# A change to a kernel

A Trainium2 kernel in raw Bass. Each change is traced through the code before it is run; then its result is given, and at the end why.

## The inputs

From the reference program:

~~~python
D_MODEL = 1024
BATCH = 1
SEQ = 512
DEPTH = 1
PLE_DIM = 256
HEAD_DIM = 64
FOX_HEADS = 8
SB_HEADS = 8
FOX_WIDTH = FOX_HEADS * HEAD_DIM
SB_WIDTH = SB_HEADS * HEAD_DIM
D_FF = 2816
Q_BLOCK = 128
EPS = 1e-6
FORGET_BIAS_INIT = 2.0
IN_SIZES = (FOX_WIDTH, FOX_WIDTH, FOX_WIDTH, FOX_HEADS, SB_WIDTH, SB_WIDTH, SB_WIDTH, D_MODEL, D_MODEL)
IN_WIDTH = 3 * FOX_WIDTH + FOX_HEADS + 3 * SB_WIDTH + 2 * D_MODEL
HY_WIDTH = 512
HY_ORDER = 2
SHORT_CONV = 3
FILTER_EMB = 33
FILTER_HIDDEN = 64
DECAY_TARGET = 1e-2
FAST_DECAY = 0.3
SLOW_DECAY = 1.5
MIN_DECAY = math.log(DECAY_TARGET) / SLOW_DECAY
MAX_DECAY = math.log(DECAY_TARGET) / FAST_DECAY
MLA_HEADS = 8
QK_NOPE = 64
QK_ROPE = 32
QK_DIM = QK_NOPE + QK_ROPE
V_DIM = 64
Q_LORA = 384
KV_LORA = 256
ATTN_WIDTH = MLA_HEADS * V_DIM
ROPE_THETA = 10000.0
IN_COLS = 4 * HY_WIDTH + Q_LORA + KV_LORA + QK_ROPE + ATTN_WIDTH + 2 * D_MODEL
_drawn_inputs = setup_inputs
def setup_inputs(seed=0):
    out = dict(first_inputs(seed))
    for name, value in second_inputs(seed + 1).items():
        if name != "x":
            out[name + "_2"] = value
    return out
def setup_inputs(seed=0):
    import zlib
    import numpy as np
    out = dict(_drawn_inputs(seed))
    spreads = {}
    factors = {'ffn1_norm': 2.677,
     'forget_bias': 33.728,
     'q_norm': 7.198,
     'k_norm': 7.061,
     'ffn2_norm': 3.365,
     'ple_norm': 26.434,
     'g_norm_2': 8.0,
     'b_gate_2': 21.549,
     'b_short_2': 8.0,
     'b_f1_2': 8.0,
     'freq_1_2': 8.0,
     'b_f2_2': 8.0,
     'freq_2_2': 8.0,
     'hy_bias_2': 3.904,
     'g_cq_2': 64.0,
     'w_uq_2': 2.817,
     'g_ckv_2': 64.0,
     'g_qn_2': 64.0,
     'g_kn_2': 64.0}
    for name, (base, spread) in spreads.items():
        noise = np.random.default_rng([zlib.crc32(name.encode()), seed]).standard_normal(out[name].shape)
        drawn = base * np.exp(spread * noise) if base else spread * noise
        out[name] = __import__('jax').numpy.asarray(drawn.astype(out[name].dtype))
    for name, factor in factors.items():
        out[name] = (out[name] * factor).astype(out[name].dtype)
    return out
~~~

## The kernel

This version passes the check below. Parts that the changes do not touch are left out, as marked.

~~~python
from contextlib import ExitStack
import math
import numpy as np
import concourse.bass as bass
from concourse import mybir
F32 = mybir.dt.float32
F32R = mybir.dt.float32r
ACT = mybir.ActivationFunctionType
ALU = mybir.AluOpType
AXX = mybir.AxisListType.X
P = 128
D = 1024
T = 512
DT = D // P
TT = T // P
DFF = 2816
FH = DFF // P // 2
HEADS = 8
HD = 64
# ... lines 20 to 24 left out
QKD = 96
WIDTH = {"k": 1024, "d": FH * P, "p": 10 * P, "q": 5 * P}
# ... lines 27 to 33 stand in the diff
    ("ffn2_down1", 8, "d"), ("ple", 8, "p"), ("spectra1_rest", 3, "k"),
    ("mla_cq", 3, "k"), ("mla_ckv", 2, "k"), ("mla_kr", 1, "k"), ("mla_z", 3, "k"),
# ... lines 36 to 39 left out
BASE, RUNS = {}, []
# ... lines 41 to 43 left out
    BASE[_name] = _u
# ... lines 45 to 63 left out
AREA_COLS = 1280
def build(nc, wk, wd, wp, wq, x_in, p_in, vec_in, constf_in, constr_in, rope_in, decay_in, pos_in,
          wf1_in, wf2_in, wf3_in, hyb_in, out, hidden_dram, spec_dram, x_dram):
    ctx = ExitStack()
    def sem(name):
        return ctx.enter_context(nc.semaphore(name))
    with ctx:
        def keep(name, shape, dt=F32):
            return ctx.enter_context(nc.sbuf_tensor(name, shape, dt))
        h_hi = keep("h_hi", [P, DT, T], F32R)
        h_lo = keep("h_lo", [P, DT, T], F32R)
# ... lines 75 to 77 left out
        arena0 = nc.sbuf_base - 109 * 1024
        xT = keep("xT", [P, DT, T])
        raw = [keep(f"raw{s}", [P, FH * P]) for s in range(2)]
        vec = keep("vec", [P, VEC_COLS])
        constf = keep("constf", [P, 4, P])
        constr = keep("constr", [P, 5, P], F32R)
        zsilu = nc.alloc_sbuf_tensor_at("zsilu", [P, T], F32, offset=nc.sbuf_base - 5 * P * 4)[:, :]
        scratch = keep("scratch", [P, 6 * T])
        forgets = nc.alloc_sbuf_tensor_at("forgets", [P, T], F32R, offset=nc.sbuf_base - 6 * T * 4)
        sumsq, square, std, rstd, *stage32 = (scratch[:, i * T:(i + 1) * T] for i in range(6))
        small = keep("small", [P, 96])
        psum = ctx.enter_context(nc.psum_tensor("psum", [P, 8 * 512], F32))
        ident, block_ones, ones, before = (constf[:, i, :] for i in range(4))
        ident_r, neg_tri, neg_ones, mask_qk, mask_kq = (constr[:, i, :] for i in range(5))
        head_sq = [square, sumsq]
        first_square = [square, std]
        def at(kib, name, shape, dt=F32):
            return nc.alloc_sbuf_tensor_at(name, shape, dt, offset=arena0 + int(kib * 1024))
# ... lines 96 to 102 left out
        ya_hi = at(0, "ya_hi", [P, 4, T], F32R)
        ya_lo = at(8, "ya_lo", [P, 4, T], F32R)
        yb_hi = at(16, "yb_hi", [P, 4, T], F32R)
        yb_lo = at(24, "yb_lo", [P, 4, T], F32R)
        prob_odd = at(16, "prob_odd", [P, TT, T])
        fk_lo = at(24, "fk_lo", [P, HEADS, T], F32R)
        fq_both = at(40, "fq_both", [P, HEADS, T], F32R)
        fq_hi = at(56, "fq_hi", [P, HEADS, T], F32R)
        fk_hi = at(72, "fk_hi", [P, HEADS, T], F32R)
        v32 = at(88, "v32", [P, TT, T])
        prob = at(96, "prob", [P, TT, T])
        probT = [at(104 + 2 * i, f"probT{i}", [P, T]) for i in range(2)]
        sq_hi = at(32, "sq_hi", [P, HEADS, T], F32R)
        sq_lo = at(48, "sq_lo", [P, HEADS, T], F32R)
        sk_both = at(64, "sk_both", [P, HEADS, T], F32R)
        v32s = at(80, "v32s", [P, TT, T])
# ... lines 119 to 121 left out
        weight = [at(103, "weight", [P, AREA_COLS]), scratch[:, 3 * T:3 * T + AREA_COLS]]
        merged_hi = at(32, "merged_hi", [P, DT, T], F32R)
        merged_lo = at(48, "merged_lo", [P, DT, T], F32R)
        gate = [at(64 + 4 * i, f"gate{i}", [P, 2, T]) for i in range(2)]
# ... lines 126 to 171 left out
        def bank(b, n=512):
            return psum[:, 512 * b:512 * b + n]
# ... lines 174 to 177 left out
        lo_ready = sem("lo_ready")
        unit_done = sem("unit_done")
# ... lines 180 to 213 left out
        def split_hi(act, u, k=0):
            s, w = u % 2, WIDTH[class_of[u]]
            act.wait_ge(landed[s], 16 * (u // 2 + 1) + k * 8)
            if not (isinstance(k, int) and u < 2):
                act.wait_ge(unit_done, u - 1 + k)
            act.activation(whi[s][:, 0:w], raw[s][:, 0:w], ACT.Copy).then_inc(hi_ready, 1)
        def split_hi_to(act, u):
            while next_hi[0] < min(u, UNITS):
                split_hi(act, next_hi[0])
                next_hi[0] += 1
        def products(pe, dst, terms, start=True, stop=True, **kw):
            n = len(terms)
            for i, (s_hi, s_lo, m_hi, m_lo) in enumerate(terms):
                pe.matmul(dst, s_hi, m_hi, start=start and i == 0, stop=False, **kw)
                pe.matmul(dst, s_hi, m_lo, start=False, stop=False, **kw)
                last = pe.matmul(dst, s_lo, m_hi, start=False, stop=stop and i == n - 1, **kw)
            return last
        def linear_piece(pe, dst, u, m_hi, m_lo, first, n, of):
            for c, (a, b) in enumerate(weight_chunks(u, first, n), first):
                last = products(pe, dst, [(a, b, m_hi[:, c, :], m_lo[:, c, :])], start=c == 0, stop=c == of - 1)
            if first + n == of:
                last.then_inc(unit_done, 1)
# ... lines 236 to 239 left out
        def linear(pe, dst, u, m_hi, m_lo, n, first=0, chunk_ready=None, ready_base=0, signal=True):
            for c, (a, b) in enumerate(weight_chunks(u, first, n)):
                if chunk_ready is not None:
                    pe.wait_ge(chunk_ready, ready_base + c + 1)
# ... lines 244 to 249 stand in the diff
                pe.wait_ge(chunk_ready, 2 * j + 2)
            for t, b in enumerate(banks):
# ... lines 252 to 255 left out
                last = products(pe, bank(b), terms, start=j == 0, stop=j == of - 1)
            last.then_inc(unit_done, 1)
        x_landed = [sem(f"x_landed{i}") for i in range(4)]
        x_stored = sem("x_stored")
        vec_landed = sem("vec_landed")
        const_landed = sem("const_landed")
        constr_landed = sem("constr_landed")
        constr_ready = sem("constr_ready")
        x_updated = sem("x_updated")
        squared = sem("squared")
        summed = sem("summed")
# ... lines 267 to 344 left out
        def update_loop(dve, base, banks, scale, squares, gain=None):
# ... lines 346 to 363 left out
            signals = [sem(f"ffn_{s}") for s in ("gate", "sigmoid", "silu", "scaled", "mid", "mid_hi", "mid_ready")]
# ... lines 365 to 473 left out
        other = (slice(HD, P), slice(0, HD))
        class FoxAttention:
# ... lines 476 to 481 left out
            def tensor_scores(self, pe, h):
                for t in range(TT):
# ... lines 484 to 486 left out
                    rows = slice(t * P, (t + 1) * P)
# ... lines 488 to 491 left out
            def tensor_turn(self, pe, h, s):
# ... lines 493 to 499 left out
                for t in range(s, TT):
                    last = pe.transpose(psum[:, 512 * (4 + s % 2) + t * P:512 * (4 + s % 2) + (t + 1) * P],
# ... lines 502 to 557 left out
            def copy_transpose(self, act, h, s):
# ... lines 559 to 563 left out
                src, dst = psum[:, 512 * (4 + s % 2) + a:512 * (5 + s % 2)], probT[s % 2][:, a:T]
                act.activation(dst, src, ACT.Copy).then_inc((self.copied0, self.copied1)[s % 2], 1)
            def scalar_outputs(self, act, h):
                for s in range(TT):
# ... lines 568 to 573 stand in the diff
                rows = main[h % 2]
                act.activation(ya_hi[rows, h // 2, :], bank(6)[rows, :], ACT.Copy).then_inc(self.out_hi, 1)
# ... lines 576 to 600 left out
            def vector_outputs(self, dve, h):
                rows = main[h % 2]
                dve.wait_ge(self.out_hi, h + 1)
                dve.tensor_tensor(ya_lo[rows, h // 2, :], bank(6)[rows, :],
                                  ya_hi[rows, h // 2, :].bitcast(F32), ALU.subtract).then_inc(self.out, 1)
        fox = FoxAttention()
        class FoxProjections:
            def __init__(self):
                (self.sq, self.sum, self.std, self.rstd, self.f32, self.hi, self.ready, self.cleared, self.forget,
# ... lines 610 to 619 stand in the diff
                        elif j:
                            pe.wait_ge(filters.spec, 6 if j == 1 else 8)
                        linear(pe, bank(j % 4), u, h_hi, h_lo, DT, chunk_ready=norm.ready if j == 0 else None,
                               ready_base=norm.base)
                    if j:
                        pe.wait_ge(self.sq, j)
                        if j > 2:
# ... lines 627 to 635 stand in the diff
                                    bank_ready={4: (self.std, 7), 5: (self.std, 8), 6: (self.forget, 1)} if j == 0 else {})
            def scalar(self, act):
                act.wait_ge(constr_landed, 16)
# ... lines 639 to 645 stand in the diff
                            act.wait_ge(self.sum, j - 1)
                        act.activation(head_sq[j % 2][:, :], bank(j % 4), ACT.Square).then_inc(self.sq, 1)
# ... lines 648 to 651 left out
                    if j:
# ... lines 653 to 659 left out
                        act.activation(rstd[:, :], std[:, :], ACT.Exp, scale=-0.5).then_inc(self.rstd, 1)
                        act.wait_ge(self.f32, i + 1)
# ... lines 662 to 685 stand in the diff
                any_finite = constf.rearrange("p a t -> p (a t)")
                for h in range(HEADS):
                    rows = other[h % 2]
                    row = vec[rows, VEC["head_row"] + h:VEC["head_row"] + h + 1]
                    dve.tensor_scalar(fq_hi[rows, h, :], any_finite[rows, :], 0.0, row, ALU.mult,
                                      ALU.add).then_inc(self.cleared, 1)
                dve.tensor_scalar(small[:, 31:32], col("q_norm"), HD ** -0.5, None, ALU.mult).then_inc(self.cleared, 1)
                for i in range(8):
# ... lines 694 to 696 left out
                    if i == 4:
                        dve.wait_ge(filters.stored, 64)
# ... lines 699 to 704 left out
                    for e in range(2):
                        h = 2 * (i % 4) + e
                        lo = fq_both[other[e], h, :] if i < 4 else fk_lo[main[e], h, :]
                        dve.tensor_tensor(lo, src[main[e], :], whole[main[e], h, :].bitcast(F32),
                                          ALU.subtract).then_inc(self.ready, 1)
                    for e in range(2):
                        h = 2 * (i % 4) + e
# ... lines 712 to 721 stand in the diff
                dve.memset(prob[:, 1, :], 1.0).then_inc(self.forget, 1)
# ... lines 723 to 728 stand in the diff
                for rows in (slice(32, 64), slice(96, 128)):
# ... lines 730 to 739 stand in the diff
                self.hi, self.ready, self.v = (sem(f"stick_{x}") for x in ("hi", "qk_ready", "v"))
            def tensor_unit(self, pe, j, first=0, n=DT):
                u = BASE["sb_q"] + j
                if first == 0:
                    pe.wait_ge(lo_ready, u + 1)
                    pe.wait_ge(*((fox.exped, TT * (HEADS - 1) + j + 1) if j < 4 else (self.ready, 4 * (j - 3))))
                linear_piece(pe, bank(j % 4), u, h_hi, h_lo, first, n, DT)
            def tensor(self, pe):
                for j in range(2, 8):
                    self.tensor_unit(pe, j)
                for j in range(4):
                    pe.wait_ge(fox.out, HEADS)
                    pe.wait_ge(lo_ready, BASE["sb_v"] + j + 1)
                    linear_by_token(pe, (4, 5, 6, 7), BASE["sb_v"] + j, j, 4, h_hi, h_lo,
                                    bank_ready={7: (merge1.seven_read, 9)} if j == 0 else {})
                    if j == 0:
                        pe.wait_ge(self.ready, 24)
                        stick.tensor_z(pe, 0)
            def scalar(self, act):
                for j in range(8):
# ... lines 760 to 765 stand in the diff
                                act.activation(sq_hi[rows, 2 * j + e, :], bank(j)[main[e], :], ACT.Copy,
                                               scale=HD ** -0.5).then_inc(self.hi, 1)
                        else:
                            act.activation(sk_both[main[e], 2 * (j - 4) + e, :], bank(j % 4)[main[e], :],
                                           ACT.Copy).then_inc(self.hi, 1)
                    if j == 2:
                        act.preload_act_table(ACT.Sigmoid)
                    if 2 <= j < 6:
                        merge1.scalar_sigmoid(act, 2 * j - 4)
                        merge1.scalar_sigmoid(act, 2 * j - 3)
                split_hi_to(act, BASE["sb_v"] + 3)
                stick.scalar_softplus(act, 0)
                split_hi_to(act, BASE["sb_v"] + 4)
                act.wait_ge(unit_done, BASE["sb_v"] + 4)
                for t in range(TT):
                    act.activation(v32s[:, t, :], bank(4 + t), ACT.Copy).then_inc(self.v, 1)
# ... lines 782 to 799 left out
        stickp = StickProjections()
        class StickBreaking:
            def __init__(self):
                (self.z, self.az, self.e, self.l, self.sp, self.masked, self.hi, self.ready, self.sums, self.weight,
                 self.outputs, self.out_hi, self.out) = (
                    sem(f"stick_{x}") for x in ("z", "abs", "exp", "ln", "softplus", "masked", "sp_hi", "sp_ready",
# ... lines 806 to 811 left out
            def tensor_z(self, pe, h):
                if h >= 2:
                    pe.wait_ge(self.weight, h - 1)
                for s in range(TT):
                    keys = slice(s * P, (s + 1) * P)
                    for q in (sq_hi, sq_lo):
                        last = pe.matmul(self.zone(h, s), sk_both[:, h, keys], q[:, h, s * P:T],
                                         start=s != 3 and q is sq_hi, stop=q is sq_lo, skip_group_check=True)
                last.then_inc(self.z, 1)
            def tensor_sums(self, pe, h):
                pe.wait_ge(self.ready, h + 1)
                for s in range(TT):
                    for j in range(s, TT):
                        tri = neg_tri if j == s else neg_ones
                        for sp in (sp_hi, sp_lo):
                            pe.matmul(self.zone(h, s, (j - s) * P), tri, sp[:, AREA[j]:AREA[j] + T - j * P],
                                      start=False, stop=False, skip_group_check=True)
                    last = pe.matmul(self.zone(h, s, 0, P), ident_r, mask_kq, start=False, stop=True,
                                     skip_group_check=True)
# ... lines 831 to 857 stand in the diff
                    act.preload_act_table_set("natural_log_exp_and_others")
                act.wait_ge(self.z, h + 1)
                if h >= 2:
                    act.wait_ge(self.ready, h - 1)
                act.activation(buf[:, :], self.whole(h), ACT.Abs).then_inc(self.az, 1)
                act.wait_ge(self.az, h + 1)
                act.activation(buf[:, :], buf[:, :], ACT.Exp, scale=-1.0).then_inc(self.e, 1)
                act.wait_ge(self.e, h + 1)
                act.activation(buf[:, :], buf[:, :], ACT.Ln, bias=1.0).then_inc(self.l, 1)
            def scalar_weight(self, act, h):
                act.wait_ge(self.sums, h + 1)
                if h >= 2:
                    act.wait_ge(self.outputs, h - 1)
                act.activation(weight[h % 2][:, :], self.whole(h), ACT.Exp).then_inc(self.weight, 1)
# ... lines 872 to 898 stand in the diff
                    dve.wait_ge(self.sp, h + 1)
# ... lines 900 to 905 stand in the diff
                    dve.tensor_copy(sp_hi[:, :], buf[:, :]).then_inc(self.hi, 1)
# ... lines 907 to 913 left out
        stick = StickBreaking()
        class SplitMerge:
            signals = [sem(f"merge_{x}") for x in ("gate", "part", "sum", "hi", "ready")]
            def __init__(self, n):
                self.gate, self.part, self.sum, self.hi, self.ready = SplitMerge.signals
# ... lines 919 to 930 stand in the diff
                    if p >= 2:
                        pe.wait_ge(self.part, self.parts + DT + 2 * p - 2)
                    else:
# ... lines 934 to 941 stand in the diff
                        self.wait_other(pe, p)
                    for g in range(2):
                        linear(pe, bank(side + 2 + g), u, yb_hi, yb_lo, 4, first=4 * g, signal=g == 1)
                for b in range(DT):
                    pe.wait_ge(lo_ready, self.out_base + b + 1)
                    if b < 2:
                        pe.wait_ge(self.gate, self.gates + 2 * DT - 2)
                    else:
                        pe.wait_ge(x_updated, self.x_base + b - 1)
                    linear(pe, bank(b % 2), self.out_base + b, merged_hi, merged_lo, DT,
                           chunk_ready=self.ready if b == 0 else None, ready_base=self.sums)
            def scalar(self, act):
                for p in range(4):
                    for g in range(2):
                        b = 2 * p + g
# ... lines 957 to 963 stand in the diff
                        self.load(act, p - 1)
                    split_hi_to(act, self.base + 3 * p + 5)
                self.load(act, 3)
                split_hi_to(act, self.out_base + DT)
            def load(self, act, p):
                act.wait_ge(self.sum, self.sums + 2 * p + 2)
                act.dma_start(xT[:, 2 * p:2 * p + 2, :], x_dram[:, 2 * p:2 * p + 2, :]).then_inc(x_landed[p], 16)
            def vector_merge(self, dve):
                for p in range(4):
                    dve.wait_ge(unit_done, self.base + 3 * p + 3)
                    dve.wait_ge(self.gate, self.gates + DT + 2 * p + 2)
                    for g in range(2):
                        dve.tensor_tensor(gated[:, g, :], gate[p % 2][:, g, :], bank(4 * (p % 2) + 2 + g),
                                          ALU.mult).then_inc(self.part, 1)
                    for g in range(2):
                        b = 2 * p + g
                        n = self.sums + b + 1
                        dve.wait_ge(self.part, self.parts + DT + b + 1)
                        dve.tensor_tensor(sum32[:, :], gated[:, g, :], xT[:, b, :], ALU.add).then_inc(self.sum, 1)
# ... lines 983 to 993 left out
                    update_x(dve, self.out_base + b, b, 0, b % 2, 1.0, squares, next_gain)
# ... lines 995 to 1005 stand in the diff
                    pe.wait_ge(lo_ready, u + 1)
                    pe.wait_ge(self.seven_read, b + 1)
                linear_piece(pe, bank(7), u, h_hi, h_lo, first, n, DT)
            def vector_gate(self, dve, b):
                dve.wait_ge(unit_done, BASE["gate1"] + b + 1)
                if b == 0:
                    dve.wait_ge(x_stored, 16)
                dve.tensor_copy(xT[:, b, :], bank(7)).then_inc(self.seven_read, 1)
# ... lines 1014 to 1034 stand in the diff
        norm_ffn2 = LateNorm(xT, DT, "ffn2_norm", SUMS["ffn2"], DT)
        ffn2 = FeedForward(2, norm_ffn2, XS["ffn2_0"], "ple_norm")
        class LayerEmbedding:
            def __init__(self, norm, x_base):
                self.norm, self.x_base, self.base = norm, x_base, BASE["ple"]
                self.landed, self.hi, self.p_ready, self.gate, self.sig, self.add = (
                    sem(f"ple_{x}") for x in ("landed", "p_hi", "p_ready", "gate", "sigmoid", "add"))
            def tensor(self, pe):
                def tile(b, k, first=False):
                    pe.wait_ge(lo_ready, self.base + b + 1 + k)
                    pe.wait_ge(x_updated, self.x_base + b - 1 + k)
                    linear(pe, bank(b % 2), self.base + b, h_hi, h_lo, DT, signal=False,
                           chunk_ready=self.norm.ready if first else None, ready_base=self.norm.base)
# ... lines 1048 to 1099 left out
        class LatentAttention:
# ... lines 1101 to 1113 left out
            def unit(self, h):
                return BASE["mla_qk"] + h - 2 if h >= 2 else BASE[("mla_first", "mla_second")[h]]
# ... lines 1116 to 1123 left out
            def tensor_latents(self, pe):
                u = BASE["mla_cq"]
                for j in range(6):
# ... lines 1127 to 1131 left out
                    if j == 3:
                        for c in range(3):
                            pe.wait_ge(self.square, c + 1)
                            last = pe.matmul(bank(7), ones, lat_sq[c][:, :], start=c == 0, stop=c == 2)
                        last.then_inc(self.total, 1)
                for c in range(3, 5):
                    pe.wait_ge(self.square, c + 1)
                    last = pe.matmul(bank(6), ones, lat_sq[c][:, :], start=c == 3, stop=c == 4)
# ... lines 1140 to 1142 left out
            def tensor_z(self, pe, j):
                pe.wait_ge(lo_ready, self.unit_z(j) + 1)
                pe.wait_ge(self.f32, j + 1)
                linear(pe, bank(j), self.unit_z(j), h_hi, h_lo, DT)
# ... lines 1147 to 1163 left out
            def tensor_v(self, pe, first):
# ... lines 1165 to 1169 left out
                for t in range(first, first + 2):
# ... lines 1171 to 1174 left out
                    last = products(pe, bank(6 + t % 2), terms)
# ... lines 1176 to 1183 left out
            def tensor_query_sum(self, pe, h):
                pe.wait_ge(self.sq, 2 * h + 2)
                pe.wait_ge(self.k_factor, 2 * h + 1)
                for t in range(TT):
                    last = pe.matmul(psum[:, 1024 + t:1025 + t], sq_q[0:QKD, t * P:(t + 1) * P], ones[0:QKD, 0:1],
                                     start=t == 0, stop=t == 3, skip_group_check=True)
                last.then_inc(self.sum, 1)
            def tensor_scores(self, pe, h, t):
# ... lines 1192 to 1201 left out
                rows, i = slice(t * P, (t + 1) * P), h % 2
                products(pe, bank(4 + t % 2), [(mq_hi[:, i, rows], mq_lo[:, i, rows], mk_hi[:, i, :],
                                                mk_lo[:, i, :])]).then_inc(self.scores, 1)
            def tensor_turn(self, pe, h, s):
# ... lines 1206 to 1212 left out
                for t in range(TT):
                    last = pe.transpose(psum[:, 512 * (6 + s % 2) + t * P:512 * (6 + s % 2) + (t + 1) * P],
# ... lines 1215 to 1490 left out
            def vector_y(self, dve, h):
                p, rows = h // 2, slice(HD * (h % 2), HD * (h % 2) + HD)
# ... lines 1493 to 1577 left out
        class Filters:
            TILES = [(0, 0), (0, 1), (1, 2), (1, 3), (0, 2), (0, 3), (1, 0), (1, 1)]
            BANKS = [(6, 7), (4, 5), (6, 1), (2, 3)]
# ... lines 1581 to 1585 left out
            def unit(self, o, m):
                return BASE[f"spectra{o}"] if m == 0 else BASE[f"spectra{o}_rest"] + m - 1
# ... lines 1588 to 1611 left out
            def tensor_tile(self, pe, o, i):
# ... lines 1613 to 1619 left out
                side, t = self.TILES[i]
                pe.matmul(bank(4 + n % 2), hid[1][:, t * P:(t + 1) * P], wf3[:, side * T:(side + 1) * T],
                          start=True, stop=True).then_inc(self.tile, 1)
            def tensor_unit(self, pe, o, m):
# ... lines 1624 to 1627 left out
                for odd in range(2):
                    for c, (w_hi, w_lo) in enumerate(weight_chunks(u, 4 * odd, 4)):
# ... lines 1630 to 1632 left out
                        last = products(pe, bank(self.BANKS[m][odd]), [(w_hi, w_lo, kf_hi[:, i, :], kf_lo[:, i, :])],
# ... lines 1634 to 1711 left out
        filters = Filters()
        def long_unit(i, z):
            return BASE[f"long{i // 2}"] + (1, 7)[i % 2] + z
        class HyenaInputs:
# ... lines 1716 to 1738 left out
            def tensor(self, pe):
                for i in range(8):
# ... lines 1741 to 1748 left out
                    for t in range(TT):
                        last = pe.transpose(psum[:, 512 * (4 + i % 2) + t * P:512 * (4 + i % 2) + (t + 1) * P],
# ... lines 1751 to 1810 left out
        class LongConvolution:
# ... lines 1812 to 1876 left out
            def tensor_back(self, pe, j):
# ... lines 1878 to 1881 left out
                for t in range(4):
                    if j == 0 and t == 2:
                        pe.wait_ge(merge2.part, merge2.parts + 4 * o + 2)
                    if o == 0:
# ... lines 1886 to 1888 left out
                        last = products(pe, bank(4 * o + t), terms, start=j == 0, stop=j == 1)
                    else:
                        for odd in range(2):
# ... lines 1892 to 1895 left out
                            last = products(pe, bank(4 * o + t)[:, a:a + 256], terms, start=j == 0 and odd == 0,
# ... lines 1897 to 1915 left out
            def scalar(self, act):
                o, base, here, there = self.o, BASE[f"long{self.o}"], 4 * self.o, self.forth(1)
# ... lines 1918 to 1962 left out
            def vector(self, dve):
# ... lines 1964 to 2003 left out
                for j in range(5):
                    if j < 4:
                        dve.wait_ge(*((self.back, 3 * o + j + 1) if j < 3 else (unit_done, self.unit_back(1) + 1)))
# ... lines 2007 to 2013 left out
                    if j:
                        dve.wait_ge(self.out_hi, 4 * o + j)
                        dve.tensor_tensor(yb_lo[:, j - 1, :], stage32[(j - 1) % 2][:, :],
                                          yb_hi[:, j - 1, :].bitcast(F32), ALU.subtract).then_inc(self.out, 1)
                dve.wait_ge(self.out, 4 * o + 4)
        long0, long1 = LongConvolution(0), LongConvolution(1)
        class SecondMerge(SplitMerge):
            def __init__(self):
# ... lines 2022 to 2027 stand in the diff
            def unit_part(self, p):
                return BASE[f"long{p // 2}"] + (5, 11)[p % 2]
            def tensor_gate(self, pe, b, at_bank):
                u = self.unit_gate(b)
                pe.wait_ge(lo_ready, u + 1)
                linear(pe, bank(at_bank), u, h_hi, h_lo, DT)
            def tensor_part(self, pe, p, first_bank, after_gates=False):
                u = self.unit_part(p)
                pe.wait_ge(lo_ready, u + 1)
                pe.wait_ge(mla.ready, 4)
                for g in range(2):
                    if after_gates:
                        pe.wait_ge(self.gate, self.gates + 2 * p + g + 1)
                    linear(pe, bank(first_bank + g), u, ya_hi, ya_lo, 4, first=4 * g, signal=g == 1)
            def scalar_gate(self, act, b, at_bank):
                act.wait_ge(unit_done, self.unit_gate(b) + 1)
                if b == 0:
                    act.wait_ge(x_stored, 32)
                act.activation(xT[:, b, :], bank(at_bank), ACT.Sigmoid, **self.bias(2 * b)).then_inc(self.gate, 1)
            def wait_gate_banks(self, pe, p):
                if p == 0:
                    pe.wait_ge(self.part, self.parts + DT)
# ... lines 2050 to 2060 left out
        stored = sem("stored")
# ... lines 2062 to 2184 left out
def _feature_units(w):
    kk, n = w.shape
    return w.reshape(kk // P, P, n // P, P).transpose(2, 1, 0, 3).reshape(n // P, P, kk)
def _token_units(w):
    kk, n = w.shape
    return w.reshape(kk // 256, 2, P, n).transpose(0, 2, 1, 3).reshape(kk // 256, P, 2 * n)
# ... lines 2191 to 2203 left out
    before = (i[:, None] < i[None, :]).astype(np.float32)
# ... lines 2205 to 2240 left out
def kernel(**inputs):
# ... lines 2242 to 2252 left out
        for half in range(2):
# ... lines 2254 to 2257 left out
    fq, fk, fv, fl, sq, sk, sv, gf, gs = [w1[:, a:b] for a, b in zip(
        [0, 512, 1024, 1536, 1544, 2056, 2568, 3080, 4104], [512, 1024, 1536, 1544, 2056, 2568, 3080, 4104, 5128])]
    flp = np.zeros((D, P), np.float32)
# ... lines 2261 to 2277 left out
    wq = np.concatenate([_feature_units(uq.reshape(384, D)), _feature_units(uk.reshape(256, D))], 2)
    uv = np.ascontiguousarray(ukv[:, :, 64:128]).reshape(256, 512)
    x2u, zu = _feature_units(hy[:, 2 * T:]), _feature_units(zh)
    gau = _feature_units(ga)
    wau = pairs(g["w_attn_out_2"][0])
    longs = [a[i:i + 1] for o in (0, 1) for a, i in (
        (gau, 4 * o), (fwd_units, 0), (x2u, 2 * o), (zu, 2 * o), (fwd_units, 1), (gau, 4 * o + 1), (wau, 2 * o),
        (inv_units, 0), (x2u, 2 * o + 1), (zu, 2 * o + 1), (gau, 4 * o + 2), (gau, 4 * o + 3), (wau, 2 * o + 1),
# ... lines 2286 to 2292 stand in the diff
        _feature_units(cq), _feature_units(ckv), _feature_units(krp), _feature_units(za), _token_units(uv),
        _feature_units(hy[:, :2 * T]), *longs,
        ends(gh, g["w_hy_out_2"][0]), _feature_units(g["w_out_2"][0]),
# ... lines 2296 to 2298 left out
    wp = np.concatenate([_feature_units(g["w_ple_gate"][0]), _feature_units(g["w_ple_proj"][0])], 2)
# ... lines 2300 to 2340 left out
~~~

## The check

Each version is built for the chip and then run in the instruction-level simulator with its race detector on. The run must end, and the outputs must be finite and agree with the reference within bounds. A version can fail by a data race, a semaphore race, a deadlock, NaN or inf, wrong values, a read of memory that it has not written, or a refusal by the build. The simulator fills memory that was never written with NaN and refuses most reads of bytes that still belong to an earlier tile.

## Change 1, to the kernel above

~~~diff
--- before.py
+++ after.py
@@ -27,7 +27,7 @@
 SEGMENTS = [
     ("ffn1_up0", 22, "k"), ("ffn1_down0", 8, "d"), ("spectra0", 1, "k"), ("ffn1_up1", 22, "k"),
     ("ffn1_down1", 8, "d"), ("spectra0_rest", 3, "k"),
-    ("fox_q", 4, "k"), ("fox_k", 4, "k"), ("fox_f", 1, "k"), ("fox_v", 4, "k"),
+    ("fox_q", 4, "k"), ("fox_f", 1, "k"), ("fox_k", 4, "k"), ("fox_v", 4, "k"),
     ("gate1", 8, "k"), ("sb_q", 4, "k"), ("sb_k", 4, "k"), ("sb_v", 4, "k"), ("part1", 4, "k"), ("merge1", 12, "k"),
     ("out1", 8, "k"),
     ("ffn2_up0", 22, "k"), ("ffn2_down0", 8, "d"), ("spectra1", 1, "k"), ("ffn2_up1", 22, "k"),
@@ -244,6 +244,7 @@
                 last = products(pe, dst, [(a, b, m_hi[:, c, :], m_lo[:, c, :])], start=c == 0, stop=c == n - 1)
             if signal:
                 last.then_inc(unit_done, 1)
+            return last
         def linear_by_token(pe, banks, u, j, of, s_hi, s_lo, chunk_ready=None, bank_ready={}):
             s = u % 2
             if chunk_ready is not None:
@@ -568,6 +569,10 @@
                     self.copy_transpose(act, h, s)
                     if s and h + 1 < HEADS:
                         self.scalar_exp(act, h + 1, s - 1)
+                    if s == 1 and h + 1 == HEADS:
+                        split_hi_to(act, BASE["sb_q"] + 3)
+                    if s == 3 and h + 1 == HEADS:
+                        split_hi_to(act, BASE["sb_q"] + 4)
                 if h + 1 < HEADS:
                     self.scalar_exp(act, h + 1, TT - 1)
                 act.wait_ge(self.summed, TT * (h + 1))
@@ -610,10 +615,16 @@
                  self.softplus, self.v) = (
                     sem(f"fox_{x}") for x in ("square", "head_sum", "std", "rstd", "f32", "hi", "qk_ready", "constants",
                                               "forget", "softplus", "v"))
+            def unit(self, j):
+                return BASE["fox_q"] + j if j < 4 else BASE["fox_k"] + j - 4
             def tensor(self, pe, norm):
                 for j in range(9):
+                    if j == 4:
+                        u = BASE["fox_f"]
+                        pe.wait_ge(lo_ready, u + 1)
+                        linear(pe, bank(6), u, h_hi, h_lo, DT)
                     if j < 8:
-                        u = BASE["fox_q"] + j
+                        u = self.unit(j)
                         pe.wait_ge(lo_ready, u + 1)
                         if j >= 4:
                             pe.wait_ge(self.f32, j - 3)
@@ -627,9 +638,6 @@
                             pe.wait_ge(self.std, j - 2)
                         pe.matmul(bank(4 + (j - 1) % 2), block_ones, head_sq[(j - 1) % 2][:, :], start=True,
                                   stop=True).then_inc(self.sum, 1)
-                u = BASE["fox_f"]
-                pe.wait_ge(lo_ready, u + 1)
-                linear(pe, bank(6), u, h_hi, h_lo, DT)
                 for j in range(4):
                     pe.wait_ge(lo_ready, BASE["fox_v"] + j + 1)
                     linear_by_token(pe, (4, 5, 7, 6), BASE["fox_v"] + j, j, 4, h_hi, h_lo,
@@ -639,7 +647,7 @@
                 act.activation(constr[:, :, :], constr32[:, :, :], ACT.Copy).then_inc(constr_ready, 1)
                 for j in range(9):
                     if j < 8:
-                        u = BASE["fox_q"] + j
+                        u = self.unit(j)
                         split_hi_to(act, u + 2)
                         act.wait_ge(unit_done, u + 1)
                         if j >= 2:
@@ -662,24 +670,27 @@
                         src, dst = stage32[i % 2], fq_both if i < 4 else fk_hi
                         for e in range(2):
                             act.activation(dst[main[e], 2 * (i % 4) + e, :], src[main[e], :], ACT.Copy).then_inc(self.hi, 1)
-                u = BASE["fox_f"]
-                split_hi_to(act, u + 3)
+                        if i == 3:
+                            split_hi_to(act, BASE["fox_k"] + 2)
+                        if i == 4:
+                            self.scalar_softplus(act)
+                act.wait_ge(self.forget, 7)
+                act.wait_ge(filters.stored, 64)
+                for h in range(1, HEADS, 2):
+                    act.activation(fk_lo[other[1], h, :], forgets[other[1], :], ACT.Copy).then_inc(self.softplus, 1)
+                split_hi_to(act, BASE["fox_v"] + 4)
+                split_hi_to(act, BASE["fox_v"] + 5)
+                act.wait_ge(unit_done, BASE["fox_v"] + 4)
+                for t, b in ((0, 4), (1, 5), (3, 6)):
+                    act.activation(v32[:, t, :], bank(b), ACT.Copy).then_inc(self.v, 1)
+                split_hi_to(act, BASE["fox_v"] + 6)
+            def scalar_softplus(self, act):
                 act.wait_ge(self.forget, 1)
                 act.activation(prob[:, 1, :], prob[:, 0, :], ACT.Abs).then_inc(self.softplus, 1)
                 act.wait_ge(self.softplus, 1)
                 act.activation(prob[:, 2, :], prob[:, 1, :], ACT.Exp, scale=-1.0).then_inc(self.softplus, 1)
                 act.wait_ge(self.softplus, 2)
                 act.activation(prob[:, 3, :], prob[:, 2, :], ACT.Ln, bias=1.0).then_inc(self.softplus, 1)
-                split_hi_to(act, BASE["fox_v"] + 3)
-                act.wait_ge(self.forget, 7)
-                act.wait_ge(filters.stored, 64)
-                for h in range(1, HEADS, 2):
-                    act.activation(fk_lo[other[1], h, :], forgets[other[1], :], ACT.Copy).then_inc(self.softplus, 1)
-                split_hi_to(act, BASE["fox_v"] + 5)
-                act.wait_ge(unit_done, BASE["fox_v"] + 4)
-                for t, b in ((0, 4), (1, 5), (3, 6)):
-                    act.activation(v32[:, t, :], bank(b), ACT.Copy).then_inc(self.v, 1)
-                split_hi_to(act, BASE["fox_v"] + 6)
             def vector(self, dve):
                 dve.wait_ge(const_landed, 16)
                 dve.wait_ge(unit_done, BASE["fox_q"])
@@ -712,10 +723,21 @@
                         again = fq_hi[main[e], h, :] if i < 4 else fk_hi[other[e], h, :]
                         dve.tensor_copy(again, whole[main[e], h, :].bitcast(F32)).then_inc(self.ready, 1)
                     dve.wait_ge(self.ready, 4 * i + 4)
+                    if i == 3:
+                        self.vector_logits(dve)
+                    elif i == 5:
+                        self.vector_sums(dve)
+                    elif i == 6:
+                        self.vector_split_sums(dve)
+                for h in range(0, HEADS, 2):
+                    dve.tensor_copy(fk_lo[other[0], h, :], forgets[other[0], :].bitcast(F32)).then_inc(self.forget, 1)
+                dve.wait_ge(unit_done, BASE["fox_v"] + 4)
+                dve.tensor_copy(v32[:, 2, :], bank(7)).then_inc(merge1.seven_read, 1)
+            def vector_logits(self, dve):
                 dve.wait_ge(unit_done, BASE["fox_f"] + 1)
                 dve.wait_ge(constr_ready, 1)
                 dve.tensor_scalar(prob[:, 0, :], bank(6), col("forget_bias"), None, ALU.add).then_inc(self.forget, 1)
-                dve.wait_ge(self.forget, 1)
+            def vector_sums(self, dve):
                 dve.wait_ge(self.softplus, 3)
                 dve.scalar_tensor_tensor(probT[0][:, :], prob[:, 0, :], 0.0, prob[:, 3, :], ALU.min,
                                          ALU.subtract).then_inc(self.forget, 1)
@@ -723,6 +745,7 @@
                 dve.wait_ge(self.forget, 3)
                 dve.tensor_tensor_scan(probT[1][:, :], prob[:, 1, :], probT[0][:, :], 0.0, ALU.mult,
                                        ALU.add).then_inc(self.forget, 1)
+            def vector_split_sums(self, dve):
                 dve.wait_ge(self.forget, 4)
                 dve.tensor_scalar(forgets[:, :], probT[1][:, :], -1.0, None, ALU.mult).then_inc(self.forget, 1)
                 dve.wait_ge(self.forget, 5)
@@ -730,10 +753,6 @@
                     dve.scalar_tensor_tensor(forgets[rows, :], probT[1][rows, :], -1.0, forgets[rows, :].bitcast(F32),
                                              ALU.mult, ALU.subtract).then_inc(self.forget, 1)
                 dve.wait_ge(self.forget, 7)
-                for h in range(0, HEADS, 2):
-                    dve.tensor_copy(fk_lo[other[0], h, :], forgets[other[0], :].bitcast(F32)).then_inc(self.forget, 1)
-                dve.wait_ge(unit_done, BASE["fox_v"] + 4)
-                dve.tensor_copy(v32[:, 2, :], bank(7)).then_inc(merge1.seven_read, 1)
         foxp = FoxProjections()
         class StickProjections:
             def __init__(self):
@@ -760,6 +779,7 @@
                     u = BASE["sb_q"] + j
                     split_hi_to(act, u + 2)
                     act.wait_ge(unit_done, u + 1)
+                    split_hi_to(act, u + 3)
                     for e in range(2):
                         if j < 4:
                             for rows in (main[e], other[e]):
@@ -831,27 +851,32 @@
                 last.then_inc(self.sums, 1)
             def tensor_outputs(self, pe, h):
                 pe.wait_ge(self.weight, h + 1)
-                if h >= 2:
-                    pe.wait_ge(self.out, h - 1)
+                if h:
+                    pe.wait_ge(self.out, h)
+                else:
+                    pe.wait_ge(stickp.v, TT)
+                    pe.wait_ge(merge1.part, 2)
                 for s in range(TT):
-                    last = pe.matmul(psum[:, 512 * (6 + h % 2) + s * P:512 * (7 + h % 2)],
-                                     v32s[:, s, (h // 2) * P:(h // 2 + 1) * P],
+                    last = pe.matmul(psum[:, 512 * 6 + s * P:512 * 7], v32s[:, s, (h // 2) * P:(h // 2 + 1) * P],
                                      weight[h % 2][:, AREA[s]:AREA[s] + T - s * P], start=s == 0, stop=s == TT - 1)
                 last.then_inc(self.outputs, 1)
             def tensor(self, pe):
+                self.tensor_sums(pe, 0)
+                pe.wait_ge(stickp.v, 2)
+                self.tensor_z(pe, 1)
                 pe.wait_ge(stickp.v, TT)
-                for h in range(HEADS):
+                merge1.tensor_part(pe, 0, 7)
+                merge1.tensor_part(pe, 1, 6)
+                for h in range(1, HEADS):
                     if h + 1 < HEADS:
                         self.tensor_z(pe, h + 1)
+                        merge1.tensor_part(pe, h + 1, 7)
+                    else:
+                        merge1.tensor_first_gate(pe, 0)
                     self.tensor_sums(pe, h)
-                    if h:
-                        self.tensor_outputs(pe, h - 1)
-                merge1.tensor_part(pe, 0, 0)
+                    self.tensor_outputs(pe, h - 1)
+                merge1.tensor_first_gate(pe, DT // 2)
                 self.tensor_outputs(pe, HEADS - 1)
-                merge1.tensor_part(pe, 1, 4)
-                pe.wait_ge(self.out, HEADS)
-                merge1.tensor_part(pe, 2, 6)
-                merge1.tensor_part(pe, 3, 2)
             def scalar_softplus(self, act, h):
                 buf = soft[h % 2]
                 if h == 0:
@@ -872,27 +897,30 @@
             def scalar_output(self, act, h):
                 act.wait_ge(self.outputs, h + 1)
                 rows = slice(HD * (h % 2), HD * (h % 2) + HD)
-                act.activation(yb_hi[rows, h // 2, :], bank(6 + h % 2)[rows, :], ACT.Copy).then_inc(self.out_hi, 1)
+                act.activation(yb_hi[rows, h // 2, :], bank(6)[rows, :], ACT.Copy).then_inc(self.out_hi, 1)
             def scalar(self, act):
-                for h in range(HEADS):
-                    if h:
-                        self.scalar_softplus(act, h)
-                    if h:
+                self.scalar_weight(act, 0)
+                for h in range(1, HEADS):
+                    self.scalar_softplus(act, h)
+                    if h >= 2:
                         self.scalar_weight(act, h - 1)
-                    if h >= 2:
                         self.scalar_output(act, h - 2)
+                    if h % 2:
+                        split_hi_to(act, BASE["part1"] + (h + 5) // 2)
                 self.scalar_weight(act, HEADS - 1)
                 self.scalar_output(act, HEADS - 2)
+                split_hi_to(act, BASE["merge1"] + 3)
                 self.scalar_output(act, HEADS - 1)
-                split_hi_to(act, BASE["part1"] + 5)
             def vector_output(self, dve, h):
                 dve.wait_ge(self.out_hi, h + 1)
                 rows = slice(HD * (h % 2), HD * (h % 2) + HD)
-                dve.tensor_tensor(yb_lo[rows, h // 2, :], bank(6 + h % 2)[rows, :],
+                dve.tensor_tensor(yb_lo[rows, h // 2, :], bank(6)[rows, :],
                                   yb_hi[rows, h // 2, :].bitcast(F32), ALU.subtract).then_inc(self.out, 1)
             def vector(self, dve):
                 for h in range(HEADS):
                     buf = soft[h % 2]
+                    if h:
+                        merge1.vector_part(dve, 0 if h == 1 else h, 7)
                     dve.wait_ge(self.l, h + 1)
                     dve.scalar_tensor_tensor(buf[:, :], self.whole(h), 0.0, buf[:, :], ALU.max,
                                              ALU.add).then_inc(self.sp, 1)
@@ -900,6 +928,8 @@
                     for s in range(TT):
                         diagonal = buf[:, AREA[s]:AREA[s] + P]
                         dve.tensor_tensor(diagonal, diagonal, before, ALU.mult).then_inc(self.masked, 1)
+                    if h == 1:
+                        merge1.vector_part(dve, 1, 6)
                     dve.wait_ge(self.masked, 4 * h + 4)
                     if h:
                         dve.wait_ge(self.sums, h)
@@ -919,12 +949,6 @@
                 self.gates, self.parts, self.sums = 2 * DT * n, 2 * DT * n, DT * n
                 self.base, self.out_base = BASE[f"merge{n + 1}"], BASE[f"out{n + 1}"]
                 self.x_base, self.landed = XS[f"out{n + 1}"], 32 + 16 * n
-            def vector_part(self, dve, p, first_bank):
-                dve.wait_ge(unit_done, self.unit_part(p) + 1)
-                for g in range(2):
-                    b = 2 * p + g
-                    dve.wait_ge(self.gate, self.gates + b + 1)
-                    dve.tensor_tensor(xT[:, b, :], xT[:, b, :], bank(first_bank + g), ALU.mult).then_inc(self.part, 1)
             def tensor(self, pe):
                 for p in range(4):
                     side = 4 * (p % 2)
@@ -934,8 +958,9 @@
                         self.wait_gate_banks(pe, p)
                     for g in range(2):
                         u = self.base + 3 * p + g
-                        pe.wait_ge(lo_ready, u + 1)
-                        linear(pe, bank(side + g), u, h_hi, h_lo, DT)
+                        if self.gate_bank(p, g) == side + g:
+                            pe.wait_ge(lo_ready, u + 1)
+                            linear(pe, bank(side + g), u, h_hi, h_lo, DT)
                     u = self.base + 3 * p + 2
                     pe.wait_ge(lo_ready, u + 1)
                     if p < 2:
@@ -957,7 +982,7 @@
                         act.wait_ge(unit_done, self.base + 3 * p + g + 1)
                         if p >= 2:
                             act.wait_ge(self.part, self.parts + DT + b - 3)
-                        act.activation(gate[p % 2][:, g, :], bank(4 * (p % 2) + g), ACT.Sigmoid,
+                        act.activation(gate[p % 2][:, g, :], bank(self.gate_bank(p, g)), ACT.Sigmoid,
                                        **self.bias(2 * b + 1)).then_inc(self.gate, 1)
                         split_hi_to(act, self.base + 3 * p + g + 3)
                     if p:
@@ -995,11 +1020,11 @@
         class FirstMerge(SplitMerge):
             def __init__(self):
                 SplitMerge.__init__(self, 0)
-                self.seven_read = sem("merge_bank_seven_read")
+                self.seven_read, self.half = sem("merge_bank_seven_read"), sem("merge_half_part")
             def bias(self, i):
                 return {}
-            def unit_part(self, p):
-                return BASE["part1"] + p
+            def gate_bank(self, p, g):
+                return 4 * (p % 2) + g if p or g else 7
             def tensor_gate(self, pe, b, first, n):
                 u = BASE["gate1"] + b
                 if first == 0:
@@ -1014,21 +1039,32 @@
             def scalar_sigmoid(self, act, b):
                 act.wait_ge(self.seven_read, b + 2)
                 act.activation(xT[:, b, :], xT[:, b, :], ACT.Sigmoid).then_inc(self.gate, 1)
-            def tensor_part(self, pe, p, first_bank):
-                u = self.unit_part(p)
-                pe.wait_ge(lo_ready, u + 1)
-                pe.wait_ge(fox.out, HEADS)
-                for g in range(2):
-                    linear(pe, bank(first_bank + g), u, ya_hi, ya_lo, 4, first=4 * g, signal=g == 1)
+            def tensor_part(self, pe, b, at_bank):
+                u, g = BASE["part1"] + b // 2, b % 2
+                if g == 0:
+                    pe.wait_ge(lo_ready, u + 1)
+                if b >= 2:
+                    pe.wait_ge(self.part, b if b > 2 else 1)
+                else:
+                    pe.wait_ge(fox.out, HEADS)
+                last = linear(pe, bank(at_bank), u, ya_hi, ya_lo, 4, first=4 * g, signal=False)
+                last.then_inc(*((unit_done, 1) if g else (self.half, 1)))
+            def vector_part(self, dve, b, at_bank):
+                dve.wait_ge(*((unit_done, BASE["part1"] + b // 2 + 1) if b % 2 else (self.half, b // 2 + 1)))
+                dve.wait_ge(self.gate, b + 1)
+                dve.tensor_tensor(xT[:, b, :], xT[:, b, :], bank(at_bank), ALU.mult).then_inc(self.part, 1)
+            def tensor_first_gate(self, pe, first):
+                if first == 0:
+                    pe.wait_ge(lo_ready, self.base + 1)
+                    pe.wait_ge(self.part, DT)
+                linear_piece(pe, bank(7), self.base, h_hi, h_lo, first, DT // 2, DT)
             def wait_gate_banks(self, pe, p):
-                pe.wait_ge(self.part, self.parts + (2, 6)[p])
+                pe.wait_ge(stick.weight, HEADS - 1 + p)
             def wait_other(self, pe, p):
-                if p == 0:
-                    pe.wait_ge(self.part, self.parts + DT)
-                    pe.wait_ge(stick.out, HEADS)
+                pe.wait_ge(stick.out, HEADS)
+                if p:
+                    pe.wait_ge(self.gate, self.gates + DT + 1)
             def vector(self, dve):
-                for p, b in enumerate((0, 4, 6, 2)):
-                    self.vector_part(dve, p, b)
                 self.vector_merge(dve)
                 self.vector_update(dve, True, "ffn2_norm")
         merge1 = FirstMerge()
@@ -2022,6 +2058,14 @@
                 SplitMerge.__init__(self, 1)
             def bias(self, i):
                 return {"bias": col("b_gate", i)}
+            def gate_bank(self, p, g):
+                return 4 * (p % 2) + g
+            def vector_part(self, dve, p, first_bank):
+                dve.wait_ge(unit_done, self.unit_part(p) + 1)
+                for g in range(2):
+                    b = 2 * p + g
+                    dve.wait_ge(self.gate, self.gates + b + 1)
+                    dve.tensor_tensor(xT[:, b, :], xT[:, b, :], bank(first_bank + g), ALU.mult).then_inc(self.part, 1)
             def unit_gate(self, b):
                 long = BASE[f"long{b // 4}"]
                 return (BASE[f"fill{b // 4}"], long + 4, long + 9, long + 10)[b % 4]
@@ -2286,7 +2330,7 @@
         (inv_units, 1))]
     wk = np.concatenate([
         ks[0][0], spectra[0:1], ks[0][1], spectra[1:4],
-        _feature_units(fq), _feature_units(fk), _feature_units(flp), _token_units(fv),
+        _feature_units(fq), _feature_units(flp), _feature_units(fk), _token_units(fv),
         _feature_units(gf), _feature_units(sq), _feature_units(sk), _token_units(sv), pairs(g["w_branch_fox"][0]),
         ends(gs, g["w_branch_sb"][0]), _feature_units(g["w_out"][0]),
         ks[1][0], spectra[0:1], ks[1][1], spectra[1:4],
~~~

### Trace

1. The diff, hunk by hunk.
 - SEGMENTS and the host `wk`: `fox_f` moves between `fox_q` and `fox_k`.
 - `linear` returns `last`.
 - `scalar_outputs` (Fox): splits to `sb_q+3` and `sb_q+4` at h=7.
 - FoxProjections `tensor`: `fox_f` into bank 6 at j==4; `unit(j)` replaces `fox_q + j`.
 - FoxProjections `scalar`: softplus (`prob`) at i==4, splits reordered.
 - FoxProjections `vector`: logits at i==3, sums at i==5 (`probT`), `forgets` at i==6.
 - Stick `scalar`: one more split per j.
 - StickBreaking: outputs only in bank 6; part units, one bank-7 tile per head, in the loop; part 1 in bank 6; first gate in bank 7.
 - SplitMerge and its subclasses: `gate_bank`, new `half` semaphore, new waits; `vector_part` moves to SecondMerge.

2. Do the unit numbers agree with PE order? PE issues fox_q 0..3, then `fox_f` at j==4, then fox_k 0..3, then fox_v. `unit(j)` gives `fox_k + j - 4` from j=4, and the host concatenates `fq, flp, fk, fv`. `unit_done` counts therefore follow the segments. At ACT j=3, `split_hi_to(act, u + 2)` reaches fox_f+1, so the `fox_f` weights are split. At j=4 it splits fox_k+1, which needs `unit_done >= fox_k`, which the `fox_f` product supplies. No cycle arises.

3. Could the logits chain deadlock? DVE logits follow `ready` 16 at i=3 and wait for `fox_f` done. ACT at i=4 waits `forget` 1, which needs nothing ACT issues later. DVE at i=5 waits `softplus` 3, issued by ACT at i=4. Counts of `forget`: logits 1, the min/subtract 2, memset 3, scan 4, negation 5, two row ranges 7, then four copies. The dropped `forget >= 1` wait is covered, since `softplus` 3 comes after ACT's own `forget` wait. The memset of `prob[:, 1, :]` also follows the Exp that reads it, by `softplus` 3.

4. Is the memory used by the early chain free? `prob` occupies 96 to 104 KiB of the arena and `probT` 104 to 108. They clear `v32` (88 to 96) and `fk_hi` (72 to 88). `prob[:, 0, :]` is now written at i==3, ahead of DVE's `filters.stored` 64 wait at i==4. The arena places of the filter buffers are left out, so this stays undecided and carries no weight.

5. Where does `forgets` live? It is placed at `offset=nc.sbuf_base - 6 * T * 4` directly after `scratch = keep("scratch", [P, 6 * T])`. `scratch` is 6·512·4 = 12288 bytes per partition, and 12288 is the amount subtracted, so `forgets` is bytes 0 to 2047 of `scratch`. The unpacking `sumsq, square, std, rstd, *stage32` makes `scratch[:, 0:T]` equal `sumsq`. `head_sq = [square, sumsq]`, so every odd j squares into the bytes of `forgets`.

6. Who uses those bytes last? At j=7 ACT writes `head_sq[1]` = `sumsq` from bank 3 and raises `sq` to 8. PE reads it in its iteration j=8: waits `sq` 8 and `std` 6, then `pe.matmul(bank(4 + (j - 1) % 2), block_ones, head_sq[(j - 1) % 2][:, :], ...)` and raises `sum` to 8.

7. Is the DVE write at i==6 after that read? `vector_split_sums` waits `forget` 4, which is DVE's own scan, then runs `dve.tensor_scalar(forgets[:, :], probT[1][:, :], -1.0, ...)`. Before it stands `ready` 28, DVE's own lo work for i=6, which needs ACT's `hi` and `rstd` for i=6. ACT produces those in its iteration j=7, right after the Square.
 The sum for i=6 is `sum` 7, the matmul on `head_sq[0]` = `square` in PE iteration 7. It is not the matmul on `sumsq`, which is `sum` 8. ACT's printed wait at j=7 is `sum` j-1 = 6.
 So the Square of j=7 is ordered before the DVE write, but PE's read is not: `sq` 8 releases PE's read, while the Ln/Exp/DVE path goes on in parallel. The Trainium skill states that engines run independently and meet only through semaphores.

8. Could another wait close it? DVE's later waits on PE (`unit_done fox_v + 4`) come after the loop. ACT's `sum` 8 is needed for i=7, in iteration j=8, whose `rstd` DVE consumes only at i=7, after `vector_split_sums`. In the old order `forgets` was written after all eight i, hence after `rstd` 8 and so after `sum` 8. A few lines of the i loop and of ACT's sum wait are left out; the i=6 result needs only `sum` 7, and no printed line gives DVE a view of `sum` 8 there. At i=5 the chain writes only `probT` and `prob`, not `forgets`, so only the i==6 placement is exposed.

9. Stick part, first trips. PE: `tensor_sums(0)`, then `stickp.v` 2 frees banks 4 and 5 for z(1), then `v` 4 before part tiles 0 (bank 7) and 1 (bank 6). ACT: weight 0 waits `sums` 1; at h=1 softplus(1) waits z 2, then splits to part1+3, where part1+2 needs `unit_done part1+1`, given by part tile 1. DVE h=1 reads bank 7 on `half` 1 and bank 6 on unit_done. Outputs(0) in bank 6 wait `part` 2. These chains progress.

10. Middle and last trips. Tile b=3 waits `part` 3, raised at DVE h=2 by tile 2; tile 2 waits `part` 1. From h=1, outputs wait `out` h, so bank 6 is read before reuse. At h=7 `tensor_first_gate(0)` waits `part` 8, given by tile 7 at DVE h=7. ACT's split to merge1+3 needs the first gate finished, which PE issues before outputs(7), while outputs(7) need `out` 7 from ACT's output(6), issued before that split. No cycle.

11. Merge banks. Gate (0,0) is read from bank 7 after `unit_done base+1`. Bank 1 waits `weight` 7, so head 6's zone has been read; p=1 waits `weight` 8. `wait_other` at p=1 waits `gate` DT+1 before bank 7 is rewritten. The `zone` lines are left out, so their exact bank split is not confirmed. The early `sb_q` splits at Fox h=7 depend on PE lines left out as well.

12. Weighing: the semaphore chains traced progress and the unit order is consistent. The one fault the printed lines show is the early write of `forgets` over `sumsq` with PE's j=8 head-sum matmul unordered against it. PE will probably read first in time, so values might survive, but a detector of unordered accesses should report it, in the Fox projections, ahead of the stick changes. The forecast is a data race in SBUF; the left-out loop waits are the main doubt.

Verdict before the run: it fails with a data race (chance of passing: 14 in 100).

### Result

The version failed with a data race.

~~~text
RaceCondition: Single-core race (core 0)
WRITE(forgets_50) without proper synchronization with prior op READ(scratch) which is PE instruction #1916, but this WRITE is only synchronized with PE instructions through #1915.
Prior Instruction I-6940 :  PE Matmult wait:S[fox_std]>=6 out=[dt.float32@psum_set+2560:[[4096, 128], [1, 512]]] in=[dt.float32@scratch_set:[[3072, 128], [1, 512]], dt.float32@constf_set+128:[[512, 128], [1, 128]]] start_tensor_calc=True stop_tensor_calc=True tile_size=(128, 128) tile_position=(0, 0)  update:S[fox_head_sum]++1
Current Instruction I-3232 : DVE TensorScalarPtr wait:S[fox_forget]>=4 out=[dt.float32r@forgets_50_set:[[512, 128], [1, 512]]] in=[dt.float32@probT1_70_set:[[512, 128], [1, 512]], -1] op0=AluOpType.mult reverse0=False op1=AluOpType.bypass reverse1=False apply_transpose=False is_tensor_scalar_addr=False is_scalar_tensor_tensor=False is_tensor_tensor_scan=False negate_second_output=False  update:S[fox_forget]++1
~~~

## Trying a fix

Steps 5 to 8 found this fault. PE #1916 is the j=8 matmul on `sumsq`, raising `fox_head_sum` to 8; DVE's `forgets` write, synchronized only through #1915, must wait for that count. Waiting inside `vector_split_sums` keeps the early i==6 placement.

~~~diff
--- before.py
+++ after.py
@@ -747,4 +747,5 @@
                                        ALU.add).then_inc(self.forget, 1)
             def vector_split_sums(self, dve):
+                dve.wait_ge(self.sum, 8)
                 dve.wait_ge(self.forget, 4)
                 dve.tensor_scalar(forgets[:, :], probT[1][:, :], -1.0, None, ALU.mult).then_inc(self.forget, 1)
~~~

Count 8 is the last raise of `sum`, so every head-sum read of `scratch` precedes the `forgets` write. PE reaches it from `sq` 8, `std` 6 and `f32` 4, none of which needs DVE's work after i=6, so no cycle arises. The main doubt is a second fault in the rewritten stick and merge loops, where `zone` and buffer lines are left out; their printed counts look consistent. Chance of passing: 80 in 100.

The patched version passed the check.

The patched version passed, which confirms that `sum` 8 was the missing order and shows that the wait brings no deadlock; it was not run on a chip. The patch cures the fault. It gives up one overlap: DVE's negation and the two row ranges after it now stand behind PE's last head sum. DVE's i=7 work stood behind that sum already, through `rstd` 8. Calling `vector_split_sums` after the i=7 work is another place to mend; no run tested it.

## Why change 1 failed

The deciding rule, from the Trainium skill, is that engines are ordered only by semaphores and that unsynchronised access to the same memory is a real hazard.

Before the change, a second wait beside the `rstd` 8 of step 8 protected these lines. PE issued `fox_f` after the j loop, so DVE's wait for `unit_done, BASE["fox_f"] + 1` came after the last head sum, because matmuls complete in program order. Moving `fox_f` to j==4 and hoisting the write removed both.

A chip run with a late PE read would get wrong sums; none was run, and PE is likely first in time.

The trace in hindsight. Steps 5 to 8 decided it, and they hold. Step 8 explained the old safety through `rstd` 8. That part leaned on left-out loop lines, while the printed `unit_done` wait on the formerly later `fox_f` shows it directly. The message settles the doubt about those lines: no wait covered the j=8 read. Step 4 and parts of step 11 also rested on left-out lines. With one wait added in `vector_split_sums`, the patched version passed, so the check found no fault in the stick and merge changes.

To carry over. When a producer is hoisted ahead of work it used to follow, list every alias of its destination's bytes. For the last read or write of them on each other engine, check which wait used to cover that access and whether it still does.
